# A change to a kernel

A Trainium2 kernel in Tile. Each change is traced through the code before it is run; then its result is given, and at the end why.

## The inputs

From the reference program:

~~~python
D_MODEL = 2048
BATCH = 1
SEQ = 512
DEPTH = 1
D_MIX = D_MODEL
POOL_WIDTH = D_MIX // 2
SSM_WIDTH = D_MIX - POOL_WIDTH
POOL_WINDOWS = (2, 4, 8, 16)
N_POOL_GROUPS = len(POOL_WINDOWS)
POOL_GROUP = POOL_WIDTH // N_POOL_GROUPS
SSM_GROUP = 16
N_SSM_GROUPS = SSM_WIDTH // SSM_GROUP
SSM_STATE = 64
PLE_DIM = 256
EPS = 1e-6
DT_MIN = 1e-3
DT_MAX = 1e-1
A_RE_MAX = -1e-4
HEAD_DIM = 128
N_HEADS_TOTAL = D_MODEL // HEAD_DIM
N_HEADS_A = N_HEADS_TOTAL // 2
N_HEADS_B = N_HEADS_TOTAL - N_HEADS_A
DIFF_QK_DIM = HEAD_DIM // 2
WIDTH_A = N_HEADS_A * HEAD_DIM
WIDTH_B = N_HEADS_B * HEAD_DIM
MIX_WIDTH = WIDTH_A + WIDTH_B
IN_PROJ_WIDTH = 3 * WIDTH_A + 3 * WIDTH_B
DILATED_PATTERNS = ((128, 1), (512, 4), (2048, 16))
D_FF = -(-8 * D_MODEL // (3 * 256)) * 256
ROPE_THETA = 10000.0
RMS_EPS = 1e-6
Q_BLOCK = 128
_drawn_inputs = setup_inputs
def setup_inputs(seed=0):
    out = dict(first_inputs(seed))
    for name, value in second_inputs(seed + 1).items():
        if name != "x":
            out[name + "_2"] = value
    return out
def setup_inputs(seed=0):
    import zlib
    import numpy as np
    out = dict(_drawn_inputs(seed))
    spreads = {}
    factors = {'norm_gain': 5.49,
     'pool_scale': 8.0,
     'a_re': 64.0,
     'a_im': 41.984,
     'log_dt': 42.064,
     'b_re': 59.024,
     'b_im': 59.128,
     'c_re': 59.432,
     'c_im': 58.4,
     'final_gain': 2.741,
     'g_pre_attn_2': 3.83,
     'g_out_a_2': 22.126,
     'lambda_k1_2': 4.821,
     'lambda_q2_2': 64.0,
     'lambda_k2_2': 64.0,
     'g_subln_b_2': 24.564,
     'g_post_attn_2': 10.019,
     'g_pre_ffn_2': 2.985,
     'g_post_ffn_2': 11.849,
     'w_ple_gate': 2.99}
    for name, (base, spread) in spreads.items():
        noise = np.random.default_rng([zlib.crc32(name.encode()), seed]).standard_normal(out[name].shape)
        drawn = base * np.exp(spread * noise) if base else spread * noise
        out[name] = __import__('jax').numpy.asarray(drawn.astype(out[name].dtype))
    for name, factor in factors.items():
        out[name] = (out[name] * factor).astype(out[name].dtype)
    return out
~~~

## The kernel

This version passes the check below. Parts that the changes do not touch are left out, as marked.

~~~python
import math
from contextlib import ExitStack
import numpy as np
import concourse.bass as bass
import concourse.tile as tile
from concourse import mybir
from concourse.masks import make_identity
F32 = mybir.dt.float32
F32R = mybir.dt.float32r
I32 = mybir.dt.int32
AF = mybir.ActivationFunctionType
ALU = mybir.AluOpType
MUL, ADD, SUB, MAX = ALU.mult, ALU.add, ALU.subtract, ALU.max
P = 128
S = 512
D = 2048
KT = D // P
# ... lines 18 to 28 left out
class Kernel:
# ... lines 30 to 33 left out
        self.wp = pool("wp", bufs=1)
        self.t4p = pool("t4p", bufs=30)
        self.t2p = pool("t2p", bufs=8)
# ... lines 37 to 40 left out
        self.auxp = pool("auxp", bufs=3, space=bass.MemoryType.PSUM)
# ... lines 42 to 46 left out
    def make_plan(self):
# ... lines 48 to 50 left out
        add = lambda segs, k0=0, nk=KT: groups.append((segs, range(k0, k0 + nk, self.KP)))
        self.paired = []
        for c0 in (2048, 0, 1024, 3072):
            for g in range(2):
                add([(win, c0 + g * S, S)])
        wg = m("w_glu")
        for q in range(4):
            add([(wg, q * 256, 256), (wg, 1024 + q * 256, 256)], 0, 8)
        wp = self.a["w_pool"].rearrange("o g c d -> (o g) c d")
        for q in range(2):
            add([(wp[2 * q], 0, 256), (wp[2 * q + 1], 0, 256)], 0, 2)
        for g in range(4):
            add([(m("w_out"), g * S, S)])
        for g in range(4):
            add([(m("w_ple"), g * S, S)], 0, 2)
            add([(m("w_ple_gate"), g * S, S)])
        for g in (2, 3):
            add([(m("w_ple_gate"), g * S, S)])
        for n, (kind, b) in enumerate(self.BATCHES):
            if n == 3:
                add([(w2, 2048 + b * S, S)])
                for c in (b * S, b * S + 256):
                    add([(w2, c, 256), (w2, 1024 + c, 256)])
                continue
            for c in (0, 1024, 0, 1024, 2048)[2 * (n > 0):]:
                c += 3072 if kind == "b" else 0
                half = [(w2, c + b * 256, 256), (w2, c + 512 + b * 256, 256)]
                if c in (3072, 4096):
                    self.paired.append(half)
                add(half if c in (3072, 4096) else [(w2, c + b * S, S)])
        order = [b * 4 + h + (8 if kind == "b" else 0) for kind, b in self.BATCHES for h in range(0, 4, 2)]
        for g in (0, 1, 2, 3, 2, 3):
            for k in order:
                add([(m("w_out_2"), g * S, S)], k, 2)
        g2, u2, d2 = m("w_gate_2"), m("w_up_2"), m("w_down_2")
        for n in (0, 1, 0, 1, *range(2, self.NS)):
            add([(g2, n * 256, 256), (u2, n * 256, 256)])
        for n in range(self.NS, self.NU):
            groups.append((((g2, n * 256), (u2, n * 256)), range(-8, 0)))
        for q in range(4):
            groups.append(([(d2, q * S, S)], self.down_order(q)))
        self.pieces = [(segs, k) for segs, ks in groups for k in ks]
        self.at = self.loaded = self.halved = 0
        self.raw, self.wts = {}, {}
# ... lines 95 to 97 left out
    KP = 2
    BATCHES = (("b", 0), ("b", 1), ("a", 0), ("a", 1))
    def side(self, steps, ticks, least=1):
        steps = list(steps)
        self.sides.append([steps, max(len(steps) / ticks, least), 0])
        return self.sides[-1]
# ... lines 104 to 112 left out
    def finish(self, s):
        for f in s[0]:
            if f is not None:
                f()
        s[0] = []
    @staticmethod
    def steps(g, n):
        def rest():
            for _ in g:
                pass
        return [lambda: next(g, None)] * (n - 1) + [rest]
    def name(self, s):
        self.n += 1
        return f"{s}_{self.n}"
    def pair(self, s):
        return self.t4p.tile([P, 2, S], F32R, tag="t4", name=self.name(s))
    def t4(self, s, shape, dt=F32):
        return self.t4p.tile(shape, dt, tag="t4", name=self.name(s))
    def t2(self, s, shape=(P, S)):
        return self.t2p.tile(list(shape), F32, tag="t2", name=self.name(s))
# ... lines 133 to 139 left out
        return self.auxp.tile([P, S], F32, tag="aux", name=self.name(s))
    def row(self, s):
        return self.rowp.tile([P, S], F32, tag="row", name=self.name(s))
    def dram(self, s, shape):
        return self.dp.tile(list(shape), F32, tag=s, name=s)
# ... lines 145 to 151 left out
    def stt(self, o, x, s, y, op0, op1):
        self.nc.vector.scalar_tensor_tensor(o, x, s, y, op0=op0, op1=op1)
# ... lines 154 to 158 left out
    def prefetch(self, nload, nsplit):
        while self.loaded < min(nload, len(self.pieces)):
            self.load()
# ... lines 162 to 164 left out
    def load(self):
        nc, KP = self.nc, self.KP
        segs, k0 = self.pieces[self.loaded]
        raw = self.wp.tile([P, KP, S], F32, tag="raw", bufs=4, name=self.name("raw"))
        o = 0
        if k0 < 0:
            v = raw.rearrange("p w (b c) -> p w b c", b=4)
            for i, (w, c0) in enumerate(segs):
                rows = lambda k: slice(k * P, k * P + P)
                nc.sync.dma_start(v[:, i, 0:2], w[rows(k0 + 8), c0:c0 + 256].rearrange("p (b c) -> p b c", b=2))
                nc.sync.dma_start(v[:, i, 3], w[rows(k0 + 16), c0:c0 + P])
                nc.sync.dma_start(v[:, i, 2], w[rows(k0 + 16), c0 + P:c0 + 256])
        else:
            for w, c0, n in segs:
                for k in self.parts(self.loaded):
                    nc.sync.dma_start(raw[:, k, o:o + n], w[(k0 + k.start) * P:(k0 + k.stop) * P, c0:c0 + n]
                                      .rearrange("(a p) n -> p a n", p=P))
                o += n
        self.raw[self.loaded] = raw
        self.loaded += 1
    def halve_steps(self):
        nc, KP, n = self.nc, self.KP, self.halved
        raw, k0 = self.raw.pop(n), self.pieces[n][1]
        self.halved += 1
        if n < len(self.pieces) - 1:
            hi = self.wp.tile([P, KP, S], F32R, tag="whi", bufs=3, name=self.name("whi"))
# ... lines 191 to 195 left out
        def plain():
            for k in self.parts(n):
                h, l, r = hi[:, k], lo[:, k], raw[:, k]
                if n < 2 * KT // KP:
# ... lines 200 to 230 left out
    def piece(self):
        self.prefetch(self.at + 6, self.at + 3)
        self.at += 1
        return self.wts.pop(self.at - 1)
    def gemm(self, x, tok=False, ps=None, half=None, hook=None):
        nc = self.nc
        nk = len(x)
        ps = ps or [self.mm() for _ in range(2 if tok and half is not None else 4)]
        cs = slice(0, S) if half is None else slice(half * 256, half * 256 + 256)
        def dot(i, k, a, hi, lo):
            c = slice(i * P, i * P + P)
            for j, (wt, xi) in enumerate(((hi, 0), (hi, 1), (lo, 0))):
# ... lines 243 to 262 left out
    def rsqrt(self, v, n):
# ... lines 264 to 266 left out
        for _ in range(3):
# ... lines 268 to 275 left out
    def rsq(self, ss, n, scale=1.0 / D):
# ... lines 277 to 284 left out
    def trig(self, sn, cs, ang, shape, tag):
# ... lines 286 to 289 left out
        self.stt(r, t, -C1, ang, MUL, ADD)
        self.stt(r, t, -C2, r, MUL, ADD)
        self.stt(r, t, -C3, r, MUL, ADD)
        self.ts(r, r, PI_LO, ALU.min, -PI_LO, MAX)
        self.act(sn, r, AF.Sin)
        self.stt(t, r, -1.0, r, MUL, MAX)
        self.act(cs, t, AF.Sin, scale=-1.0, bias=self.halfpi[:shape[0]])
    def exp(self, o, x, shape, tag):
        n, r, p = (self.t2(f"{tag}{q}", shape) for q in "nrp")
        b = self.t2p.tile(list(shape), I32, tag="t2", name=self.name(tag))
# ... lines 300 to 302 left out
        self.stt(r, n, -0.693359375, x, MUL, ADD)
        self.stt(r, n, 0.693359375 - math.log(2), r, MUL, ADD)
        self.ts(r, r, -0.5, MAX, 0.5, ALU.min)
        self.ts(p, r, 1.0 / 5040, MUL)
        for f in (720, 120, 24, 6, 2, 1):
            self.stt(p, p, 1.0 / f, r, ADD, MUL)
# ... lines 309 to 311 left out
    def setup(self):
# ... lines 313 to 319 left out
        vecs = self.const("vecs", [P, sum(n for _, n in VECS)])
# ... lines 321 to 326 left out
    def load_x(self):
        self.xt = []
        for k in range(0, KT, 2):
            t = self.t4("x", [P, 2, S])
# ... lines 331 to 335 left out
        self.X = [None] * KT
    def scale_x(self, k):
        raw, g = self.xt[k], self.cols["norm_gain"][:, k:k + 1]
        pr = self.X[k] = self.pair("X")
        self.act(pr[:, 0, :], raw, AF.Identity, scale=g)
        self.stt(pr[:, 1, :], raw, g, pr[:, 0, :].bitcast(F32), MUL, SUB)
# ... lines 342 to 352 left out
    def ssm_scalars(self):
        nc, a, c = self.nc, self.a, self.const
        G = 64
        w = self.t4("ssw", [P, 14, G])
        are, aim, dt, lam, mag, ang, sn, cs, den, nre, t = (w[:, i, :] for i in range(11))
# ... lines 358 to 392 left out
        tmp = self.t4("sstmp", [P, 2, 4, G])
# ... lines 394 to 413 left out
    def ssm_tables(self):
        nc, a, q = self.nc, self.a, self.q
        G, N, CH = 64, 64, 16
        b1, b2 = self.t4("b1", [P, G, CH]), self.t4("b2", [P, G, CH])
# ... lines 418 to 428 left out
        self.bb1, self.bb2 = self.t4("bb1", [P, G, CH]), self.t4("bb2", [P, G, CH])
        t = self.t4("bbt", [P, G, CH])
# ... lines 431 to 440 left out
        self.dsk = self.t4("dsk", [P, 8, 2, 16])
# ... lines 442 to 446 left out
    def c_table(self, which):
        d = self.t4("d", [P, 64, 16])
# ... lines 449 to 453 left out
    def powers(self, dst, i0, gs, m1, m2):
        ng = gs.stop - gs.start
        shp = [P, ng, 8, 16]
        tmp = self.t4("pwt", shp)
# ... lines 458 to 462 left out
    def ssm_in_steps(self, h):
# ... lines 464 to 467 left out
        st = [dict() for _ in range(4)]
        gs = [slice(h * 32 + j * 8, h * 32 + j * 8 + 8) for j in range(4)]
        def pw(j):
            st[j]["pw"] = self.t4("pw", [P, 8, 8, 16])
            self.powers(st[j]["pw"], 1, gs[j], self.bb1, self.bb2)
        def wb(j, g4):
            if g4 == 0:
                st[j]["wb"] = self.t4("wb", [P, 8, P])
# ... lines 476 to 480 left out
        def uu(j):
            if h == 0:
                self.U[j] = self.t4("U", [P, 2, 8, 64])
# ... lines 484 to 494 left out
        steps = [lambda: pw(0)]
        for j in range(4):
            steps += [lambda j=j: (uu(j), wb(j, 0)), lambda j=j: wb(j, 1)]
            if j < 3:
                steps.append(lambda j=j: pw(j + 1))
            steps.append(lambda j=j: xx(j))
        return steps
# ... lines 502 to 512 left out
    def ssm_out_steps(self):
        nc = self.nc
        self.g = [None] * 8
        st = {}
        def init():
            self.d2 = self.c_table(1)
            self.kd = self.dram("kd", [8, P, 2, 256])
            z = self.t4("z", [P, 8, P])
            nc.gpsimd.memset(z, 0.0)
            for h in range(2):
                nc.gpsimd.dma_start(self.kd[:, :, h, P:].rearrange("n p e -> p n e"), z)
            m, d = self.t2("dm", [P, 16]), self.dsk.rearrange("p n h c -> p (n h) c")
            self.tt(m, self.quads[:, :16], self.quads[:, 16:], ADD)
            self.tt(d, d, m[:, None, :].to_broadcast([P, 16, 16]), MUL)
        def tab(n):
            o = st["o", n] = self.t4("O", [P, 2, 4, 8, 16])
            for h in range(2):
                self.powers(o[:, h], 0, slice(h * 32 + n * 4, h * 32 + n * 4 + 4), self.d1, self.d2)
        def kk(n):
            ps = self.aux("kk")
            bb = self.bb1.rearrange("p g c -> p (g c)")
            for h in range(2):
                for lag0 in range(2):
                    for q in range(4):
                        g = h * 32 + n * 4 + q
                        x = self.d1[:, g, :] if lag0 else st["o", n][:, h, q, 1:8].rearrange("p i c -> p (i c)")
                        c = slice(h * P + 112, h * P + P) if lag0 else slice(h * P, h * P + 112)
                        w = min(g, 62) * 16
                        nc.tensor.matmul(ps[q * 32:q * 32 + 32, c], bb[:, w:w + 32], x, start=True, stop=True)
            e = self.t2("e", [P, 2, P])
            nc.scalar.copy(e, ps[:, :256].rearrange("p (h e) -> p h e", h=2))
            self.tt(e[:, :, 112:], e[:, :, 112:], self.dsk[:, n], ADD)
            nc.gpsimd.dma_start(self.kd[n, :, :, :P], e)
            T = st["T", n] = self.t4("T", [P, 8, P])
            kd = self.kd[n]
            for i in range(8):
                h, q = divmod(i, 4)
                row = q * 32 + (16 if h * 32 + n * 4 + q == 63 else 0)
                (nc.sync if h else nc.gpsimd).dma_start(
                    T[:, i, :], bass.AP(tensor=kd.tensor, offset=kd.offset + h * 256 + row * 512,
                                        ap=[[16, 8], [512, 16], [1, P]]))
        def sx(j):
            st["yv", j] = self.t4("yv", [P, 8, P])
            for h in range(2):
                sx = st["sx", j, h] = self.t2("sx", [P, 8, 64])
                nc.vector.memset(sx[:, :, 0], 0.0)
                for r in range(2):
                    nc.scalar.copy(sx[r * 64:r * 64 + 64, :, 1:64],
                                   self.XS[h * 64:h * 64 + 64, 0:63, r, j * 8:j * 8 + 8].rearrange("p k g -> p g k"))
        def mm(j, g4):
            T, o = st.pop(("T", 2 * j + g4)), st.pop(("o", 2 * j + g4))
            ps = self.aux("mm")
            for gg in range(4):
                g = g4 * 4 + gg
                out = [ps[h * 64:h * 64 + 64, gg * P:(gg + 1) * P] for h in range(2)]
                for h in range(2):
                    nc.tensor.matmul(out[h], self.U[j][:, h, g, :], T[:, h * 4 + gg, :], start=True, stop=False)
                for h in range(2):
                    nc.tensor.matmul(out[h], st["sx", j, h][:, g, :], o[:, h, gg].rearrange("p i c -> p (i c)"),
                                     start=False, stop=True)
            nc.scalar.copy(st["yv", j][:, :, g4 * 64:(g4 + 1) * 64].rearrange("p i (g c) -> p g i c", g=4),
                           ps.rearrange("p (g i c) -> p g i c", g=4, i=8))
        def fin(j, s2):
            if s2 == 0:
                st["gt", j] = self.t4("g", [P, 2, S])
            gt = [st["gt", j][:, h] for h in range(2)]
            ps = self.aux("fin")
            for b in range(4):
                nc.tensor.transpose(ps[:, b * P:(b + 1) * P], st["yv", j][:, 7 - (4 * s2 + b), :], self.ident)
            for h in range(2):
                self.act(chunked(gt[h])[:, 4 * s2:4 * s2 + 4, :],
                         ps.rearrange("p (b h k) -> p b h k", h=2, k=64)[:, :, h, :], AF.Gelu_apprx_tanh)
# ... lines 585 to 595 stand in the diff
            if n % 2 and n > 2:
                steps += [lambda j=n // 2: fin(j - 1, 0), lambda j=n // 2: fin(j - 1, 1)]
        return steps + [lambda: fin(3, 0), lambda: fin(3, 1)], [lambda f=f: halve(f) for f in range(8)]
    def gates(self, n, dst):
        nc = self.nc
        for g in range(2):
            ps = self.gemm(self.X)
            for i in range(4):
                t = self.t2("gt")
                if n == 0:
                    self.tt(natural(t), chunked(ps[i]), chunked(self.r1row), MUL)
                else:
                    self.tt(t, ps[i], self.r1row, MUL)
                    self.act(t, t, AF.Silu)
                f = g * S + i * P
                nc.scalar.dma_start(dst[f:f + P, :], t)
    def pool_steps(self):
        nc = self.nc
        rc = self.const("rc", [P, 16])
        self.PX = [None] * 8
        st = {}
        def init():
            it = self.const("rci", [P, 16], I32)
            nc.gpsimd.iota(it, pattern=[[1, 16]], base=1, channel_multiplier=0)
            nc.vector.tensor_copy(rc, it)
            nc.vector.reciprocal(rc, rc)
        def load(f):
            st[f] = self.t2("pu")
            nc.sync.dma_start(st[f], self.pin[f * P:(f + 1) * P, :])
        def mean(f):
            w = 2 << (f // 2)
            u = v = st.pop(f)
            two = self.t4("pv", [P, 2, S])
            for i in range(f // 2 + 1):
                n, o = 1 << i, two[:, i % 2]
                nc.vector.tensor_copy(o[:, :n], v[:, :n])
                self.tt(o[:, n:], v[:, n:], v[:, :S - n], ADD)
                v = o
            self.tt(v[:, :w], v[:, :w], rc[:, :w], MUL)
            self.tt(v[:, :w], v[:, :w], u[:, :w], SUB)
            self.stt(v[:, w:], v[:, w:], 1.0 / w, u[:, w:], MUL, SUB)
            pr = self.PX[f] = self.pair("pl")
            nc.scalar.copy(chunked(pr[:, 0, :]), natural(v))
            self.tt(chunked(pr[:, 1, :]), natural(v), chunked(pr[:, 0, :].bitcast(F32)), SUB)
        steps = [init, lambda: load(0)]
        for f in range(8):
            if f < 7:
                steps.append(lambda f=f: load(f + 1))
            steps.append(lambda f=f: mean(f))
        return steps
    def w_pool(self):
        nc = self.nc
        for gp in range(2):
            hi, lo = self.piece()
            for i in range(4):
                g = 2 * gp + i // 2
                ps = self.mm()
                f = gp * 4 + i
                gt = self.t2("pg")
                nc.sync.dma_start(gt, self.pgate[f * P:(f + 1) * P, :])
                for k in range(2):
                    for j, (wt, xi) in enumerate(((hi, 0), (hi, 1), (lo, 0))):
                        nc.tensor.matmul(ps, wt[:, k, i * P:(i + 1) * P], self.PX[2 * g + k][:, xi, :],
                                         start=(k == 0 and j == 0), stop=(k == 1 and j == 2))
                self.stt(gt, ps, self.cols["pool_scale"][:, f:f + 1], gt, MUL, MUL)
# ... lines 661 to 663 left out
    def glu(self):
        nc = self.nc
        self.Y = [None] * 16
        for q in range(4):
            gts = [self.t2("sg") for _ in range(2)]
# ... lines 669 to 679 left out
    def w_out(self, ada):
        nc = self.nc
        self.H, self.PX = [], []
        def px(k):
            t = self.t2("p")
            nc.sync.dma_start(t, self.a["pT"][k * P:(k + 1) * P, :])
            self.PX.append(self.pair("px"))
            self.split(self.PX[k], t)
        for g in range(4):
            xs = []
            def load(f):
                xs.append(self.t2("hx"))
                nc.sync.dma_start(xs[-1], self.a["xT"][f * P:(f + 1) * P, :])
            load(4 * g)
            load(4 * g + 1)
            if g == 3:
                self.finish(ada)
                self.side([lambda k=k: px(k) for k in range(2)], 8, 0)
            ps = self.gemm(self.Y)
            for i in range(4):
                if i < 2:
                    load(4 * g + i + 2)
# ... lines 702 to 705 left out
                self.H.append(pr)
    def ple(self):
# ... lines 708 to 714 left out
        def evict(g, ps, pp, cs):
            sgs = [self.t2("sg") for _ in range(4)]
            for i in range(4):
                self.act(sgs[i][:, cs], ps[i][:, cs], AF.Sigmoid)
            for i in range(4):
# ... lines 720 to 727 left out
                else:
                    self.tt(acc[0][:, cs], acc[0][:, cs], sq[:, cs], ADD)
                    self.stt(acc[1][:, cs], sq[:, cs], fg2[:, f:f + 1], acc[1][:, cs], MUL, ADD)
        def norm(hf):
            cs = slice(hf * 256, hf * 256 + 256)
# ... lines 733 to 737 left out
            self.ts(v, ps[:, :4], 1.0 / D, MUL)
# ... lines 739 to 750 left out
        for g in range(4):
            ps = self.gemm(px)
            pp = self.t4("pp", [P, 2, S]), self.t4("pp", [P, 2, S])
            pp = [pp[i // 2][:, i % 2, :] for i in range(4)]
            for i in range(4):
                nc.scalar.copy(pp[i], ps[i])
                if i % 2 == 0:
                    h2 = self.t4("h2", [P, 2, S])
                self.h2.append(h2[:, i % 2, :])
                H = self.H[4 * g + i].bitcast(F32)
                self.tt(self.h2[-1], H[:, 0, :], H[:, 1, :], ADD)
            pps.append(pp)
# ... lines 763 to 767 left out
        s = self.side(self.norm_steps(norm(0), 0), 32)
        for g in (2, 3):
            evict(g, self.gemm(self.H, half=1), pps[g], slice(256, S))
        self.finish(s)
    def norm_steps(self, g, hf, lead=4):
        n = lambda: next(g, None)
        st = [None] * lead + [n, None, n, None, None, None, lambda: (n(), n())]
        return st + [lambda k=k: self.mod_step(k, hf) for k in range(KT)]
# ... lines 776 to 782 left out
    def colsum(self, ps, acc, cs=slice(0, S)):
        for n, c in enumerate(range(cs.start, cs.stop, P)):
            self.nc.tensor.matmul(ps[:, n:n + 1], acc[:, c:c + P], self.ones, start=True, stop=True)
    def ada_setup(self):
        self.sc = self.const("siluc", [P, 16])
        self.tc.keep_in_program_order(self.nc.scalar.activation(self.sc, self.cols["c_2"], AF.Silu))
# ... lines 789 to 793 left out
    def ada_steps(self):
        nc = self.nc
        w = self.a["w_ada_2"].rearrange("o k n -> (o k) n")
        st = {}
        def load(i):
            if i < 192 and i not in st:
                c, kp = divmod(i, 8)
                st[i] = self.t4("wa", [P, 2, S])
                ld = nc.sync.dma_start(st[i], w[kp * 256:(kp + 1) * 256, c * S:(c + 1) * S].rearrange("(a p) n -> p a n", p=P))
                if c >= 20:
                    self.tc.keep_in_program_order(ld)
        def step(c, kp):
            load(c * 8 + kp)
            if c * 8 + kp + 1 != 160:
                load(c * 8 + kp + 1)
            if kp == 0:
                st["acc", c] = self.t2("ada")
            acc, t = st["acc", c], st.pop(c * 8 + kp)
            for i in range(2):
# ... lines 813 to 815 left out
                else:
                    self.stt(acc, t[:, i, :], self.sc[:, k:k + 1], acc, MUL, ADD)
        def turn(c):
            t = self.t2("adt")
            nc.vector.transpose(t, st.pop(("acc", c)))
            st["sum", c] = self.small("ada", 16, 2)
            nc.vector.tensor_reduce(st["sum", c], t.rearrange("p (b i) -> p b i", i=32), axis=mybir.AxisListType.X, op=ADD)
        def fin(c):
            ps = self.aux("fin")
            nc.tensor.matmul(ps[:32, :16], self.quads, st.pop(("sum", c)), start=True, stop=True)
# ... lines 826 to 829 left out
        def part(c0, c1):
            steps = []
            for c in range(c0, c1):
                for kp in range(8):
                    steps.append(lambda c=c, kp=kp: step(c, kp))
                    if kp == 1 and c > c0:
                        steps.append(lambda c=c: turn(c - 1))
                    if kp == 5 and c > c0:
                        steps.append(lambda c=c: fin(c - 1))
            return steps + [lambda: turn(c1 - 1)] + [None] * 3 + [lambda: fin(c1 - 1)]
# ... lines 840 to 846 left out
    def mod_step(self, k, hf, src=None):
        dst, x, rrow, co, sh = self.modding
        cs = slice(hf * 256, hf * 256 + 256)
# ... lines 850 to 856 left out
        self.stt(t, x[k][:, cs], co[:, k:k + 1], rrow[:, cs], MUL, MUL)
        self.act(pr[:, 0, cs], t, AF.Identity, bias=sh[:, k:k + 1])
        self.stt(pr[:, 1, cs], t, sh[:, k:k + 1], pr[:, 0, cs].bitcast(F32), ADD, SUB)
    def attn_tables(self):
        nc, a = self.nc, self.a
        big = self.bigp.tile([P, 8, S], F32, tag="big", name="tab")
        cosA, sinA, cosB, sinB, mult, mskA, mskB, posf = (big[:, i, :] for i in range(8))
        self.tab = (cosA, sinA, cosB, sinB, mult, mskA, mskB)
        fr = self.const("freq", [P, 2])
        nc.gpsimd.dma_start(fr, a["freq"])
        pos = self.t2p.tile([P, S], I32, tag="t2", name="pos")
        nc.gpsimd.dma_start(pos, a["positions_2"].to_broadcast([P, S]))
        nc.vector.tensor_copy(posf, pos)
        for i, (cs, sn) in enumerate(((cosA, sinA), (cosB, sinB))):
# ... lines 871 to 877 left out
        yi = self.t2p.tile([P, S], I32, tag="t2", name="yi")
# ... lines 879 to 896 left out
    def lambdas(self):
        nc, a = self.nc, self.a
        v = self.t2("lam", [P, 4, 64])
        for i, n in enumerate(("lambda_q1_2", "lambda_k1_2", "lambda_q2_2", "lambda_k2_2")):
# ... lines 901 to 910 left out
    def project(self, x, cs, sn, h):
        ps = self.gemm(x)
        o = self.qk()
# ... lines 914 to 916 left out
    def qk(self):
        o = [self.t4("qk", [P, 2, S]) for _ in range(2)]
# ... lines 919 to 928 left out
    def values(self, x):
        ps = self.gemm(x, tok=True)
        v = [self.t4("v", [P, 2, S]) for _ in range(2)]
# ... lines 932 to 934 left out
    def logits(self, qs, ks, i):
        n = (i + 1) * P
        ps = [self.aux("logits") for _ in qs]
# ... lines 938 to 955 left out
    def head_steps(self, kind, qs, ks, v, h, gain, f):
        nc = self.nc
        mult, mskA, mskB = self.tab[4:]
        st = {}
        def scores(i):
# ... lines 961 to 963 left out
            if kind == "a":
# ... lines 965 to 967 left out
            else:
# ... lines 969 to 974 left out
                self.ts(d1, d1, self.lam, MUL, -1.0, MUL)
                self.stt(p, p1, d1, p, MUL, ADD)
            st["p", i] = p
        def turn(i):
            p = st.pop(("p", i))
            pt = self.aux("turn")
            for b in range(i + 1):
                nc.tensor.transpose(pt[:, b * P:(b + 1) * P], p[:, b * P:(b + 1) * P], self.ident)
            st["pT", i] = self.t2("pT", [P, (i + 1) * P])
            nc.scalar.copy(st["pT", i], pt[:, :(i + 1) * P])
        def mix(i):
            pT = st.pop(("pT", i))
            po = self.aux("mix")
            for b in range(i + 1):
                nc.tensor.matmul(po[:, :P], pT[:, b * P:(b + 1) * P], v(b, h), start=(b == 0), stop=(b == i))
            nc.vector.tensor_copy(st["os"][:, i * P:(i + 1) * P], po[:, :P])
            junk = self.t2("oq", [P, P])
            self.act(junk, po[:, :P], AF.Square, accum_out=st["ss"][:, i:i + 1])
            if i < 3:
                return
            den, ss, os = st["den"], st["ss"], st["os"]
            nc.vector.reciprocal(den, den)
            self.tt(ss, ss, den, MUL)
            self.tt(ss, ss, den, MUL)
            r = self.rsq(ss, 4, scale=1.0 / P)
            fc = self.small("f", 4)
            self.tt(fc, r, den, MUL)
            for i in range(4):
                self.ts(os[:, i * P:(i + 1) * P], os[:, i * P:(i + 1) * P], fc[:, i:i + 1], MUL)
        def last():
            os, pm = st["os"], self.aux("last")
            for i in range(4):
                nc.tensor.transpose(pm[:, i * P:(i + 1) * P], os[:, i * P:(i + 1) * P], self.ident)
            mx = self.t2("mx")
            self.ts(mx, pm, gain, MUL)
            if self.keep:
                self.M[f] = self.pair("M")
                self.split(self.M[f], mx)
            else:
                nc.sync.dma_start(self.mixd[f * P:(f + 1) * P, :], mx)
        b = lambda g, i: lambda: g(i)
        return [(b(scores, i), b(turn, i), b(mix, i)) for i in range(4)], last
    def attn_steps(self, kind, b, heads, q, k, v):
        units = []
        for h in heads:
            if kind == "b":
                two = lambda t: [t[h][:64], t[h][64:]]
                u, last = self.head_steps("b", two(q), two(k), v, h, self.gsub, 8 + b * 4 + h)
            else:
                u, last = self.head_steps("a", [q[h]], [k[h]], v, h, self.cols["g_out_a_2"], b * 4 + h)
            units += [(*x, last if i == 3 else None) for i, x in enumerate(u)]
        steps = []
        for n in range(len(units) + 6):
            for back, which in ((0, 0), (1, 1), (2, 2), (6, 3)):
                if 0 <= n - back < len(units) and units[n - back][which]:
                    steps.append(units[n - back][which])
        return steps[:-1] + [None] * 6 + steps[-1:]
    def attention(self):
        nc = self.nc
        cosA, sinA, cosB, sinB = self.tab[:4]
        self.mixd, self.x1d = self.dram("mixd", [D, S]), self.dram("x1d", [S, D])
        self.order = [b * 4 + h + (8 if kind == "b" else 0) for kind, b in self.BATCHES for h in range(4)]
# ... lines 1037 to 1050 stand in the diff
            self.M[f] = self.pair("M")
            self.split(self.M[f], t)
        s = self.side(self.norm_steps(self.norm1(1), 1), 32)
        q, k = self.qk(), self.qk()
        for hf in range(2):
            cs = slice(hf * 256, hf * 256 + 256)
            for o in (q, k):
                ps = self.gemm(x, half=hf)
                for i in range(4):
# ... lines 1060 to 1066 stand in the diff
            t = (cosB, sinB, 32) if kind == "b" else (cosA, sinA, 64)
            if n == 3:
                break
            if n == 0:
                self.side(self.rope(q, *t) + self.rope(k, *t), 10)
            else:
                q, r = self.project(x, *t)
                self.side(r, 10)
                k, r = self.project(x, *t)
                self.side(r, 10)
            v = self.values(x)
            if s:
                self.finish(s)
            s = self.side(self.attn_steps(kind, b, range(4), q, k, v), (47, 47, 31)[n])
        v = self.values(x)
        qk, r = self.project(x, *t)
        self.finish(s)
        self.keep = True
        self.side([None] * 2 + [lambda f=f: load(f) for f in self.order[:12]], 14)
# ... lines 1086 to 1092 stand in the diff
        M = Lazy(self.M, self.order)
        co = self.const("cogt", [P, 16])
        self.tt(co, self.mod[:, 32:48], self.cols["g_post_attn_2"], MUL)
        corow = [self.row("rrow")] + [self.wide(s) for s in ("rxrow", "acc1", "acc2")]
        self.side([None] * 2 + [lambda g=g: self.rows(corow[g], co[:, 4 * g:4 * g + 4], 4) for g in range(4)], 12)
        x = [[self.t4("mo", [P, 2, S]) for _ in range(2)] for _ in range(4)]
        mo = lambda b, g: x[b][g // 2][:, g % 2, :]
        ss = self.ss = self.const("ssf", [P, 2, 4, 4])
        self.x2d = self.dram("x2d", [S, D])
        def evict(g, ps, b0):
            for i, p in enumerate(ps):
                self.act(self.t2("sq"), p, AF.Square, accum_out=ss[:, 0, b0 + i, g:g + 1])
                self.tt(mo(b0 + i, g), p, corow[g], MUL)
        def root(n, b0, st):
# ... lines 1107 to 1118 stand in the diff
            st["n", g] = [self.t2("xn") for _ in range(2)]
            for i in range(2):
                self.ts(st["n", g][i], mo(b0 + i, g), st[1][:, i:i + 1], MUL)
        def turn(g, st):
            n = st.pop(("n", g))
            st["t"] = [self.aux("turn") for _ in range(2)]
            for i in range(4):
                for b in range(2):
                    nc.tensor.transpose(st["t"][i // 2][:, (i % 2 * 2 + b) * P:(i % 2 * 2 + b + 1) * P],
                                        n[b][:, i * P:i * P + P], self.ident)
        def mod(k, hf, st):
            i = k % 4
            self.mod_step(k, hf, st["t"][i // 2][:, i % 2 * 256:i % 2 * 256 + 256])
            st["done"] = k
# ... lines 1133 to 1142 stand in the diff
            s = self.side(steps, len(steps))
            def until(k):
                while st["done"] < k:
                    f = s[0].pop(0)
                    if f:
                        f()
# ... lines 1149 to 1155 stand in the diff
        def halves():
            for hf in range(2):
                hook = chain(hf)
                for n in range(2):
                    if hf == 0:
                        evict(n + 2, self.gemm(M, tok=True, half=1), 2)
                    else:
                        self.up(n, self.gemm(F, half=0, hook=hook0 if n == 0 else None), slice(0, 256))
                hook0 = hook
            self.low.close()
            self.F, self.M = F, None
            if self.NS < self.NU:
                self.sp = self.ctx.enter_context(tc.tile_pool(name="sp", bufs=1, reuse_waits="tile"))
                self.C = [None] * 8
                self.side([None] * 10 + [x for k in range(4) for x in (lambda k=k: self.sums(k), *[None] * 4)], 32)
            for n in range(2):
                self.up(n, self.gemm(F, half=1, hook=hook if n == 0 else None), slice(256, S))
        halves()
        for n in range(2, self.NS):
            hook = None
            if n == self.NS - 1 < self.NU - 1:
                hook = lambda k: self.sums(k // 2 + 1) if k in (6, 8, 10, 12) else None
            self.up(n, self.gemm(F, hook=hook))
    def up(self, n, ps, cs=slice(0, S)):
        for i in range(2):
            t = self.t2("u")
            self.act(t[:, cs], ps[i][:, cs], AF.Silu)
            self.tt(t[:, cs], t[:, cs], ps[2 + i][:, cs], MUL)
            self.nc.gpsimd.dma_start(self.us[n][i * P:(i + 1) * P, cs], t[:, cs])
    def sums(self, k):
        nc = self.nc
        A, B = self.F[k], self.F[k + 8]
        x, y = self.t2("sa"), self.t2("sb")
        for t, pr in ((x, A), (y, B)):
            v = pr.bitcast(F32)
            self.tt(t, v[:, 0, :], v[:, 1, :], ADD)
        s, r = self.t2("s12", (P, 2, 256)), self.t2("s34", (P, 2, 256))
        self.tt(s[:, 0], y[:, 256:], x[:, 256:], SUB)
        self.tt(s[:, 1], s[:, 0], x[:, :256], ADD)
        self.tt(r[:, 0], x[:, :256], x[:, 256:], SUB)
        self.tt(r[:, 1], s[:, 1], y[:, :256], SUB)
        s12 = self.t4("s12", [P, 2, 2, 256], F32R)
        if k % 2 == 0:
            self.s3 = self.t4("s3", [P, 2, 2, 256], F32R)
            if k < 4:
                self.s4 = self.t4("s4", [P, 2, 2, 256], F32R)
        s3 = self.s3[:, k % 2]
        s4 = self.s4[:, k % 2] if k < 4 else A[:, :, 256:]
        for pr, src in ((s12, s), (s3, r[:, 0]), (s4, r[:, 1])):
            nc.scalar.copy(pr[:, 0], src)
            self.tt(pr[:, 1], src, pr[:, 0].bitcast(F32), SUB)
        op = lambda t: (t[:, 0], t[:, 1])
        self.C[k] = (op(A[:, :, :256]), op(s12[:, :, 1]), op(B[:, :, :256]), op(s3), op(s12[:, :, 0]), op(s4),
                     op(B[:, :, 256:]))
    RIGHT = ((0, 0), (1, 1), (0, 3), (0, 1), (1, 0), (0, 2), (1, 2))
    def seven(self, n, todo, after):
        nc = self.nc
        ps = [(self.mm if j < 5 else lambda: self.aux("p7"))().rearrange("p (w t) -> p w t", w=2) for j in range(7)]
        c, v, w = (self.t2(x, (P, 2, 256)) for x in ("c1", "cv", "cw"))
        out = [self.t2(f"c{x}", (P, 2, 256)) for x in (11, 22, 12, 21)]
        ev = {
# ... lines 1217 to 1231 left out
        for k in range(8):
            W = self.take()
            steps = self.ahead() + [lambda: None] * 4
            plan = {0: steps[0], 1: steps[1], 3: steps[2], 5: steps[3]}
            for j, (part, slot) in enumerate(self.RIGHT):
                hi, lo = W[2 * part:2 * part + 2]
                for s in range(2):
                    for i, (wt, xi) in enumerate(((hi, 0), (hi, 1), (lo, 0))):
# ... lines 1240 to 1247 left out
                if todo and (k > 0 or j > 0):
                    todo.pop(0)()
# ... lines 1250 to 1253 left out
    def take(self):
# ... lines 1255 to 1257 left out
        return self.wts.pop(self.at - 1)
# ... lines 1259 to 1261 left out
    def ffn(self):
# ... lines 1263 to 1269 left out
        def fetch(nload, nsplit):
            while ready[0] < min(nload, len(order)):
                i = ready[0]
                if i < NU or i % NU >= R:
                    u = order[i][1]
                    raws[i] = [self.t2("ur") for _ in range(2)]
                    for j in range(2):
                        self.tc.keep_in_program_order(
                            nc.sync.dma_start(raws[i][j], self.us[u][j * P:(j + 1) * P, :]))
                ready[0] += 1
            while ready[1] < min(nsplit, len(order)):
                i = ready[1]
                if i in raws:
                    us[i] = [self.pair("u") for _ in range(2)]
                    for pr, src in zip(us[i], raws.pop(i)):
# ... lines 1285 to 1299 left out
        def gain():
            co = self.const("cogf", [P, 16])
            self.tt(co, self.mod[:, 80:96], self.cols["g_post_ffn_2"], MUL)
            self.G = [self.t4("G", [P, 2, S]) for _ in range(2)]
# ... lines 1304 to 1312 left out
        def x2_load(b):
            x2[b] = [self.t4("x2", [P, 2, S]) for _ in range(2)]
            for h in range(2):
                self.tc.keep_in_program_order(
                    nc.sync.dma_start(x2[b][h].rearrange("p a n -> p (a n)"),
                                      self.x2d[b * P:(b + 1) * P, h * 1024:h * 1024 + 1024]))
        ada = self.side([None] * 4 + self.ada(20, 24), 80)
        i = 0
        for q in range(4):
            if q % 2 == 0:
                for b in range(4):
                    f[b * 2 + q // 2] = self.t4("f", [P, 2, S])
            ps = [self.mm() for _ in range(4)]
            tail = 4 if q == 3 else 0
            if q == 3:
                self.side([lambda b=b: x2_load(b) for b in range(4)], 20, 0)
            for n in range(NU - tail):
                fetch(i + 4, i + 2)
                hi, lo = self.piece()
                u, k0 = us.pop(i) if i % NU < NU - R or q == 3 else us[i], order[i][1]
                for a in range(2):
                    for b in range(4):
                        for j, (xi, wt) in enumerate(((0, hi), (1, hi), (0, lo))):
# ... lines 1336 to 1343 left out
            self.side([None] * 2 + [lambda b=b, q=q: square(b, q) for b in range(4)], 12)
            if q == 1:
                self.finish(ada)
                self.side(self.steps(gain(), 5) + [lambda b=b, q=q: scale(b, q) for q in range(2) for b in range(4)], 30)
            if q == 2:
                self.side([None] * 4 + [lambda b=b: scale(b, 2) for b in range(4)], 20)
        fetch(i + 4, i + 4)
        w = [self.piece() for _ in range(4)]
        u = [us.pop(i + n) for n in range(4)]
        for b in range(4):
            for n in range(4):
                for a in range(2):
                    for j, (xi, h) in enumerate(((0, 0), (1, 0), (0, 1))):
# ... lines 1357 to 1364 left out
            for h in range(2):
                self.stt(x2[b][h], f[2 * b + h], r, x2[b][h], MUL, ADD)
# ... lines 1367 to 1376 left out
def layouts(a):
    r = {n: a[n] for n in INS}
    r["xT"] = a["x"][0].reshape(64, 8, D).transpose(2, 1, 0).reshape(D, S)
    r["pT"] = a["p"][0, 0].T
    r["vecs"] = np.concatenate([a[n].reshape(-1, P) for n, _ in VECS]).T
# ... lines 1382 to 1398 left out
        self.tiles, self.order = tiles, order
# ... lines 1400 to 1403 left out
def blocks(K, a, dbg):
# ... lines 1405 to 1412 left out
    K.ud = [K.dram(f"ud{f}", [8, 16 * 512]) for f in range(8)]
# ... lines 1414 to 1417 left out
    s = K.side([None] * 5 + K.steps(K.ssm_scalars(), 7), 16)
    ps = K.gemm(K.X, hook=lambda k: K.scale_x(k + 4) if k + 4 < KT else None)
    first = [K.t2("u") for _ in range(4)]
    for i in range(4):
        K.nc.scalar.copy(first[i], ps[i])
    K.finish(s)
    out, halve = K.ssm_out_steps()
    n1 = lambda: next(norm, None)
    K.side([None, n1, None, n1] + [None] * 6 + [n1] + [lambda i=i: put(i, first[i], first[i]) for i in range(4)], 15)
    ssm = K.side([None] + K.steps(K.ssm_tables(), 5) + [None] * 4 + K.ssm_in_steps(0) + K.ssm_in_steps(1)
# ... lines 1428 to 1431 left out
    K.pin, K.pgate, K.sgate = (K.dram(n, [1024, S]) for n in ("pin", "pgate", "sgate"))
# ... lines 1433 to 1435 left out
    ada = K.side(ada[:24] + [None] * 28 + ada[24:], 96, 0)
# ... lines 1437 to 1439 left out
    K.finish(ssm)
    K.finish(ada)
    for f in halve:
        f()
    K.side(K.pool_steps(), 30)
    K.glu()
    K.w_pool()
    K.side([None] * 24 + [x for f in K.steps(K.attn_tables(), 7) for x in (f, None, None, None, None)], 90)
    ada = K.side(K.ada(5, 9), 48, 0)
    K.w_out(ada)
    ada = K.side(K.ada(9, 12), 60, 0)
    K.ple()
    K.finish(ada)
# ... lines 1453 to 1455 left out
def kernel(**inputs):
# ... lines 1457 to 1460 left out
    for n, v in layouts({n: np.asarray(v) for n, v in inputs.items()}).items():
        arrays[f"in_{n}_dram"] = v
        aps[n] = nc.dram_tensor(f"in_{n}_dram", v.shape, mybir.dt.from_np(v.dtype), kind="ExternalInput").ap()
    out = nc.dram_tensor("out_0_dram", (1, S, D), F32, kind="ExternalOutput").ap()
# ... lines 1465 to 1467 left out
~~~

## The check

Each version is built for the chip and then run in the instruction-level simulator with its race detector on. The run must end, and the outputs must be finite and agree with the reference within bounds. A version can fail by a data race, a semaphore race, a deadlock, NaN or inf, wrong values, a read of memory that it has not written, or a refusal by the build. The simulator fills memory that was never written with NaN and refuses most reads of bytes that still belong to an earlier tile. Tile gives a tile its slot at its first write; tiles of one tag take their slots in the order in which the code first writes them, while other ready work may be reordered; a deadlock over slots is found when the kernel is built.

## Change 1, to the kernel above

~~~diff
--- before.py
+++ after.py
@@ -585,11 +585,11 @@
         def halve(f):
             self.g[f] = self.pair("g")
             self.split(self.g[f], st["gt", f % 4][:, f // 4])
-        steps = [init, None, lambda: tab(0), None, lambda: tab(1), None, lambda: tab(2), None, lambda: kk(0), None,
+        steps = [init, None, lambda: tab(0), None, lambda: tab(1), None, lambda: tab(2), lambda: kk(0), None, lambda: kk(1), None,
                  lambda: sx(0)]
         for n in range(8):
-            if n < 7:
-                steps.append(lambda n=n: (n < 5 and tab(n + 3), kk(n + 1)))
+            if n < 6:
+                steps.append(lambda n=n: (n < 5 and tab(n + 3), kk(n + 2)))
             steps.append(lambda n=n: mm(n // 2, n % 2))
             if n % 2 and n < 7:
                 steps.append(lambda n=n: sx(n // 2 + 1))
@@ -1037,14 +1037,21 @@
         self.M = [None] * KT
         self.keep = False
         x, fg = self.H, self.cols["final_gain"]
+        self.x1f = self.dram("x1f", [D, S])
+        turned = {}
         def x1(f):
             t = self.t2("x1")
             self.stt(t, self.h2[f], fg[:, f:f + 1], self.rxrow, MUL, MUL)
+            nc.sync.dma_start(self.x1f[f * P:(f + 1) * P, :], t)
+        def back(f):
+            turned[f] = self.t2("x1")
+            nc.sync.dma_start(turned[f], self.x1f[f * P:(f + 1) * P, :])
+        def turn(f):
             u = self.t2("x1t")
-            nc.vector.transpose(u, t)
+            nc.vector.transpose(u, turned.pop(f))
             for b in range(4):
                 nc.gpsimd.dma_start(self.x1d[:, f * P + b * 32:f * P + b * 32 + 32].rearrange("(c p) i -> p c i", p=32),
-                                  u[b * 32:b * 32 + 32, :].rearrange("p (c i) -> p c i", i=32))
+                                    u[b * 32:b * 32 + 32, :].rearrange("p (c i) -> p c i", i=32))
         def load(f):
             t = self.t2("ml")
             nc.sync.dma_start(t, self.mixd[f * P:(f + 1) * P, :])
@@ -1060,7 +1067,9 @@
                     nc.scalar.copy(o[i][:, cs], ps[i][:, cs])
             if hf == 0:
                 self.finish(s)
-        self.side([None] * 14 + [lambda f=f: x1(f) for f in range(KT)], 60, 0)
+        self.side([lambda f=f: x1(f) for f in range(KT)], 40)
+        self.x1s = self.side([None] * 44 + [x for f in range(KT) for x in (lambda f=f: back(f), None, lambda f=f: turn(f),
+                                                                          *[None] * 4)], 156)
         self.adas = self.side(self.ada(12, 20), 165, 0)
         s = None
         for n, (kind, b) in enumerate(self.BATCHES):
@@ -1086,7 +1095,7 @@
         s = self.side(r + self.attn_steps(kind, b, (0, 1), qk[:2], qk[2:], v), 16)
         qk, r = self.project(x, *t)
         self.finish(s)
-        self.side(r + self.attn_steps(kind, b, (2, 3), [0, 0] + qk[:2], [0, 0] + qk[2:], v), 11)
+        self.side(r + [None] * 6 + self.attn_steps(kind, b, (2, 3), [0, 0] + qk[:2], [0, 0] + qk[2:], v), 13)
         self.modding = self.H = None
     def w_out2(self):
         nc, tc = self.nc, self.tc
@@ -1107,12 +1116,17 @@
             v = self.small("w2s", 2, 2)
             nc.vector.tensor_reduce(v, ss[:, n, b0:b0 + 2], axis=mybir.AxisListType.X, op=ADD)
             st[n] = self.rsq(v, 2)
-        def load(b, g, st):
-            st[b, g] = self.t2("xr")
-            nc.gpsimd.dma_start(st[b, g], self.x1d[b * P:(b + 1) * P, g * S:(g + 1) * S])
+        x1s = {}
+        def load(b0):
+            x1 = x1s[b0] = [[self.t4("xr", [P, 2, S]) for _ in range(2)] for _ in range(2)]
+            for g in range(2):
+                for b in range(2):
+                    tc.keep_in_program_order(
+                        nc.gpsimd.dma_start(x1[b][g].rearrange("p g n -> p (g n)"),
+                                            self.x1d[(b0 + b) * P:(b0 + b + 1) * P, g * 1024:g * 1024 + 1024]))
         def add(b, g, st):
             o = mo(b, g)
-            self.stt(o, o, st[0][:, b % 2:b % 2 + 1], st.pop((b, g)), MUL, ADD)
+            self.stt(o, o, st[0][:, b % 2:b % 2 + 1], x1s[b & 2][b % 2][g // 2][:, g % 2], MUL, ADD)
             self.act(self.t2("sq"), o, AF.Square, accum_out=ss[:, 1, b, g:g + 1])
             nc.gpsimd.dma_start(self.x2d[b * P:(b + 1) * P, g * S:(g + 1) * S], o)
         def normed(g, b0, st):
@@ -1133,10 +1147,8 @@
         def chain(hf):
             b0, st = 2 * hf, {"done": -1}
             units = [(b0 + i, g) for g in range(4) for i in range(2)]
-            steps = [lambda: [load(*u, st) for u in units[:3]], None, lambda: root(0, b0, st), None]
-            for n, u in enumerate(units):
-                steps.append(lambda n=n, u=u: (add(*u, st), n < 5 and load(*units[n + 3], st)))
-            steps += [None, lambda: root(1, b0, st), None, lambda: normed(0, b0, st), None]
+            steps = [None, None, lambda: root(0, b0, st), None] + [lambda u=u: add(*u, st) for u in units]
+            steps += [lambda: hf == 0 and load(2), lambda: root(1, b0, st), None, lambda: normed(0, b0, st), None, None, None]
             for g in range(4):
                 steps += [lambda g=g: (turn(g, st), g < 3 and normed(g + 1, b0, st)), None]
                 steps += [lambda k=k: mod(k, hf, st) for k in range(4 * g, 4 * g + 4)]
@@ -1149,7 +1161,10 @@
             return until
         for g in range(4):
             evict(g, self.gemm(M, tok=True, half=None if g < 2 else 0), 0)
+            if g == 0:
+                self.finish(self.x1s)
         self.finish(self.adas)
+        load(0)
         F = self.M
         self.mod_begin(F, None, None, ("g_pre_ffn_2",), 3)
         self.us = [self.dram(f"us{n}", [256, S]) for n in range(self.NU)]
~~~

### Trace

1. Hunks in order.
 - `ssm_out_steps`: `kk(1)` moves before the loop. The loop now runs `kk(n + 2)` for n < 6. This touches tag t4 (`T`, `O`), tag t2 (`e`), the aux banks and DRAM `kd`.
 - `attention`: `x1(f)` now stores to the new DRAM `x1f`. `back(f)` reloads it into a t2 tile, and `turn(f)` transposes it and stores to `x1d`.
 - Sides: x1 becomes 16 steps with `least=1`. The new `x1s` is 44 Nones plus 16 times 7 steps, over 156 ticks.
 - Last attention side: six Nones added, 11 ticks becomes 13.
 - `w_out2`: the `xr` tiles move from t2 (one per unit) to t4 (four tiles [P,2,S] per `b0`), loaded by `load(b0)`. `add` indexes `x1s`, `chain` loses its loads, and `finish(self.x1s)` and `load(0)` are added.

2. SSM indices. The prologue runs tab(0), tab(1), tab(2), kk(0), kk(1), sx(0).
 - n=0: tab(3), kk(2), mm(0,0). kk(2) reads `st["o", 2]`, written in the prologue.
 - n=4: tab(7), kk(6), with o6 from n=3. n=5: only kk(7), with o7 from n=4. n=6 and n=7: none.
 - mm pops T and o of 2j+g4 = n, and T[n] was made two trips earlier. The last, T[7], comes from n=5 and is used at n=7. Every index 0..7 is covered once.

3. Is `kd` still complete before `T` is read? `init` writes columns P: for all n, kk(n) writes `kd[n, :, :, :P]`, then the T loads read `kd[n]`. The `kd[n, :, :, :P]` store and the T loads stay inside one call, and `init` still stands first in the steps, so only the distance between calls moved. Closed by `nc.gpsimd.dma_start(self.kd[n, :, :, :P], e)` standing before the loads.

4. Does one more live `T` lock the 30 t4 slots? Around n=0 the tiles include O0..O3, `pwt`, T0, T1 and T2, besides U (4), bb1, d1, d2, dsk and possibly X (16). That can reach 30 or more, and the total cannot be formed because lines 1428 to 1439 are left out.
 - The question becomes whether the waiting tile can be served. O3 may wait for T0 or O0, whose last reader is mm(0).
 - mm(0) needs T0, O0, U[0], sx(0) and an aux bank. None of these is a later t4 tile.
 - The aux tile before it belongs to kk(2), which reads o2, bb1 and d1, is evicted into t2 tile `e`, and does not need T2 to release its bank.
 - mm(0) can therefore run while O3 waits, and it frees two slots. `yv` is needed only by the copy after those matmuls. The next trips repeat this shape. No cycle appears in the printed lines, but the margin is one slot thinner.

5. x1 operands. `stt(t, self.h2[f], fg, self.rxrow)` reads the full 512 columns of `rxrow`. Does dropping the 14 Nones let it run before the second half is normed?
 - The side holding `norm1(1)` is finished by `if hf == 0: self.finish(s)`, inside the loop that precedes the x1 side. The body of `norm1` is left out, but its steps have all been issued. Closed.

6. `x1f` round trip. The side has 16 steps over 40 ticks, and `max(len(steps) / ticks, least)` gives max(0.4, 1) = 1 per tick, so x1(15) is issued near tick 16. back(0) follows 44 Nones at 156/156 = 1 per tick, hence near tick 45. Every store precedes its load in code.
 - The Trainium skill's DMA page says that two DMAs through one engine are not ordered and that completion semaphores are needed. `x1f` is made by `self.dram`, the helper that also makes `mixd`, a pool tile, so the dependency is tracked and the load waits for the store's semaphore.
 - Rows f*P..f*P+P match on both sides.

7. `turn(f)` pops `turned[f]` two steps after `back(f)`, and the next back is 7 steps later, so one tile is held across ticks. The name `turn` is local to `attention`; `head_steps` has its own. The lambdas bind f by default argument. The transpose is SBUF to SBUF as before, and the four x1d stores are only re-indented.

8. Do the eight t2 slots lock?
 - Held until a later t2 allocation: two `os` at most if they are t2 (line left out; one head waits six steps for `last`), two ada accumulators briefly, and one `turned`. That is five, leaving three for `scores`.
 - `p(i-1)` drains through PE transposes into aux and `pT` through matmuls into aux, and those banks are freed only once `pT` and `oq`, new t2 tiles, are written.
 - The temporaries of `scores` stand in left-out lines. With p and p1 the sum is 7. `turn` itself needs one more tile, `u`. This is tight, but the printed lines show no cycle.

9. Last side. Two heads give 8 units: 26 steps, six Nones before the final one, so 32 plus r and 6. A run of attention gemms with periods (47, 47, 31) for 3, 3 and 2 gemms suggests 16 ticks per gemm.
 - The last two heads are consumed at the positions 14 and 15 of `M`. 13 ticks ends before 14. `Lazy` and the tick placement are left out, but the margin is consistent.

10. `load(b0)` in `w_out2`. The destination `x1[b][g].rearrange("p g n -> p (g n)")` is [128, 1024], and the source is rows (b0+b)*P of x1d, columns g*1024..+1024.
 - `add(b, g)` takes `x1s[b & 2][b % 2][g // 2][:, g % 2]`. b=1, g=3 gives set 0, tile [1][1], slice 1, columns 1536..2047. b=2, g=0 gives set 2, tile [0][0]. All are right.
 - x1d is complete in issue: `self.finish(self.x1s)` stands after g=0, before `load(0)`. Ticks from n=0 add to about 160, so the side has mostly ended already. The operand is SBUF fp32, legal for VectorE.

11. When does set 2 exist? chain(0) runs the adds of set 0 and then `lambda: hf == 0 and load(2)`. chain(1) adds from set 2, and its `hf == 0` is false. chain(1) is built after chain(0), and `hook0` in the first `up` gemm drives chain(0) up to the F tiles, past that step. Closed by `while st["done"] < k`.

12. t4 slots in `w_out2`. M 16, mo for blocks 0 and 1: 4, first halves for blocks 2 and 3: 2, set 0: 4, giving 26. `load(2)` reaches 30 before set 0 is released, and the adds that release it stand earlier. The two remaining mo tiles bring it to 28 with set 2 in place of set 0.
 - The F pairs need no slots of their own, since `F = self.M`. Afterwards F 16 + mo 8 + set 2 4 = 28. No cycle is seen.
 - `keep_in_program_order` stands on the gpsimd loads, which come after the `x1d` stores they rely on.

13. Removed loads. `add` no longer pops `st[(b, g)]`, no remaining printed line reads that key, and `root(0, ...)` still precedes the adds. The extra Nones only lengthen the side, whose period is `len(steps)`.

14. Forecast. The indices, producers and DRAM order all close. The riskiest new access is the `x1d` read in `load(0)`, closed by `self.finish(self.x1s)` before it. What remains is slot pressure in t2 during attention and in t4 during `ssm_out_steps`, where a lock at build time is possible but no cycle follows from the printed lines. A pass is the likelier outcome, with deadlock as the main alternative.

Verdict before the run: it passes the check (chance of passing: 72 in 100).

### Result

The version passed the check. It also gave the right result on a Trainium2 chip.

## Why change 1 passed

A near version deadlocked:

~~~text
DeadlockException: Deadlock detected!
Tile oq_1612_9934 (needed by I-9935, InstActivation from kernel.py::155) is waiting for a slot of tag 't2' of pool 't2p' (bufs=8); all of that tag's slots are held by ada_1562_9740, os_1575_9782, pT_1607_9908, p_1600_9875, x1t_1557_9718, x1t_1558_9719, x1t_1559_9720, x1t_1560_9721.
Tile turn_1622_9995 (needed by I-9996, InstMatmult from kernel.py::982) is waiting for a slot of tag 'aux' of pool 'auxp' (bufs=3); all of that tag's slots are held by logits_1614_9937, logits_1615_9938, mix_1611_9931.
[cut]
~~~

From that version to this one (the hunks that bear on the fault; 2 others are left out):

~~~diff
--- before.py
+++ after.py
@@ -1038,18 +1038,19 @@
         self.keep = False
         x, fg = self.H, self.cols["final_gain"]
-        turned = []
+        self.x1f = self.dram("x1f", [D, S])
+        turned = {}
         def x1(f):
             t = self.t2("x1")
             self.stt(t, self.h2[f], fg[:, f:f + 1], self.rxrow, MUL, MUL)
-            if f % 4 == 0:
-                turned[:] = [self.t2("x1t", [P, 4, 4, 32]) for _ in range(4)]
-            for c in range(4):
-                nc.vector.transpose(turned[c][:, :, f % 4, :], t[:, c * P:c * P + P].rearrange("p (c i) -> p c i", i=32))
-            if f % 4 == 3:
-                for c in range(4):
-                    for b in range(4):
-                        nc.gpsimd.dma_start(self.x1d[c * P:c * P + P, f // 4 * S + b * P:f // 4 * S + b * P + P]
-                                            .rearrange("(c p) i -> p c i", p=32),
-                                            turned[c][b * 32:b * 32 + 32].rearrange("p c f i -> p c (f i)"))
+            nc.sync.dma_start(self.x1f[f * P:(f + 1) * P, :], t)
+        def back(f):
+            turned[f] = self.t2("x1")
+            nc.sync.dma_start(turned[f], self.x1f[f * P:(f + 1) * P, :])
+        def turn(f):
+            u = self.t2("x1t")
+            nc.vector.transpose(u, turned.pop(f))
+            for b in range(4):
+                nc.gpsimd.dma_start(self.x1d[:, f * P + b * 32:f * P + b * 32 + 32].rearrange("(c p) i -> p c i", p=32),
+                                    u[b * 32:b * 32 + 32, :].rearrange("p (c i) -> p c i", i=32))
         def load(f):
             t = self.t2("ml")
@@ -1067,5 +1068,7 @@
             if hf == 0:
                 self.finish(s)
-        self.side([None] * 6 + [lambda f=f: x1(f) for f in range(KT)], 52, 0)
+        self.side([lambda f=f: x1(f) for f in range(KT)], 40)
+        self.x1s = self.side([None] * 44 + [x for f in range(KT) for x in (lambda f=f: back(f), None, lambda f=f: turn(f),
+                                                                          *[None] * 4)], 156)
         self.adas = self.side(self.ada(12, 20), 165, 0)
         s = None
~~~

The risky place is tag `t2`, eight slots, shared in `attention` by `ada`, `os`, `p`, `pT`, `oq` and the x1 tiles. The near version made `turned[:] = [self.t2("x1t", [P, 4, 4, 32]) for _ in range(4)]` and filled the four tiles over four `x1(f)` steps, so all four stayed held while attention steps ran between them. Its message shows this: `x1t_1557_9718` to `x1t_1560_9721` plus `ada`, `os`, `pT` and `p` fill the eight slots. `oq` in `mix` then finds none, and `turn` waits for an `aux` slot held by `logits` twice and `mix`.

This version holds less. `x1(f)` takes one t2 tile and stores it to `x1f` within its step. `back(f)` takes one tile, which `nc.vector.transpose(u, turned.pop(f))` releases two side steps later, and `u` is made and stored inside that same step. The side runs one step per tick (156 over 156), and the next `back` is seven steps after the last, so only one x1 tile is carried between steps. With `ada`, `os`, `pT` and `p` that makes five, where the near version had eight.

The rule, that a tile waits for a slot of its tag and a cycle is refused at build, comes from the message and the stated check.

The trace in hindsight. The forecast was right. Step 8 decided it, by counting one carried `turned` tile; it rested on left-out lines of `scores`, and the pass settles its doubt.

Step 9 holds. The side covers two heads, with f = `b * 4 + h` = 6 and 7, and in `self.order` these stand at positions 14 and 15, the last pair. Its margin argument still rests on the unseen body of `Lazy`.

Step 12 counts correctly: before `load(2)` blocks 2 and 3 have one mo tile each, which gives its 26 and 30, and its later 28 is 16 M, 8 mo, 4 set 2.

Steps 4 and 12 left t4 pressure open; the build settles both. Step 5 leaned on the unseen body of `norm1`.

To carry over. When side work shares a tag's few slots with attention steps, count the tiles it carries from one side step to the next, and add those the interleaved steps hold while asking for another.
